# A change to a kernel

A Trainium2 kernel in Tile. Each change is traced through the code before it is run; then its result is given, and at the end why.

## The inputs

From the reference program:

~~~python
D_MODEL = 1024
BATCH = 1
SEQ = 512
DEPTH = 1
DEC_BATCH = 1
DEC_SEQ = 64
PAST_LEN = 512
CHUNK = 64
N_HEADS = 16
KV_HEADS = 4
HEAD_DIM = 64
GROUP = N_HEADS // KV_HEADS
WINDOW = 128
N_WIN_CHUNKS = WINDOW // CHUNK
BAND = WINDOW + CHUNK
CONV_W = 31
D_CONV = D_MODEL
D_FF = ((8 * D_MODEL // 3 + 255) // 256) * 256
NUM_BUCKETS = 32
MAX_DISTANCE = 128
EPS = 1e-6
NEG = -1e30
Q_W = N_HEADS * HEAD_DIM
KV_W = KV_HEADS * HEAD_DIM
IN_W = Q_W + 2 * KV_W + 2 * D_CONV + 2 * D_MODEL
kernel_name = "chunk_causal_hybrid_swa_conformer_step"
_drawn_inputs = setup_inputs
def setup_inputs(seed: int = 0) -> dict:
    key = jax.random.key(seed)
    ks = jax.random.split(key, 32)
    f32 = jnp.float32
    nrm = lambda k, s, sc: jax.random.normal(k, s, f32) * sc
    return {
        "x_prompt": nrm(ks[0], (BATCH, SEQ, D_MODEL), 1.0),
        "x_sample": nrm(ks[1], (DEC_BATCH, DEC_SEQ, D_MODEL), 1.0),
        "cache_k": nrm(ks[2], (DEPTH, DEC_BATCH, WINDOW, KV_HEADS, HEAD_DIM), 1.0),
        "cache_v": nrm(ks[3], (DEPTH, DEC_BATCH, WINDOW, KV_HEADS, HEAD_DIM), 1.0),
        "cache_conv": nrm(ks[4], (DEPTH, DEC_BATCH, CONV_W - 1, D_CONV), 0.5),
        "c_prompt": nrm(ks[5], (BATCH, D_MODEL), 1.0),
        "c_sample": nrm(ks[6], (DEC_BATCH, D_MODEL), 1.0),
        "rel_table": nrm(ks[7], (NUM_BUCKETS, N_HEADS), 0.5),
        "w_ada": nrm(ks[8], (DEPTH, D_MODEL, 6 * D_MODEL), 0.5 * D_MODEL ** -0.5),
        "b_ada": nrm(ks[9], (DEPTH, 6 * D_MODEL), 0.01),
        "norm1_g": 1.0 + nrm(ks[10], (DEPTH, D_MODEL), 0.02),
        "norm2_g": 1.0 + nrm(ks[11], (DEPTH, D_MODEL), 0.02),
        "w_in": nrm(ks[12], (DEPTH, D_MODEL, IN_W), D_MODEL ** -0.5),
        "sink": nrm(ks[13], (DEPTH, N_HEADS), 0.5),
        "w_attn_out": nrm(ks[14], (DEPTH, Q_W, D_MODEL), Q_W ** -0.5),
        "dw_w": nrm(ks[15], (DEPTH, CONV_W, D_CONV), CONV_W ** -0.5),
        "dw_b": nrm(ks[16], (DEPTH, D_CONV), 0.01),
        "conv_ln_g": 1.0 + nrm(ks[17], (DEPTH, D_CONV), 0.02),
        "conv_ln_b": nrm(ks[18], (DEPTH, D_CONV), 0.01),
        "w_conv_out": nrm(ks[19], (DEPTH, D_CONV, D_MODEL), D_CONV ** -0.5),
        "w_out": nrm(ks[20], (DEPTH, D_MODEL, D_MODEL), D_MODEL ** -0.5),
        "w_ffn_up": nrm(ks[21], (DEPTH, D_MODEL, 2 * D_FF), D_MODEL ** -0.5),
        "w_ffn_down": nrm(ks[22], (DEPTH, D_FF, D_MODEL), D_FF ** -0.5),
        "final_g": 1.0 + nrm(ks[23], (D_MODEL,), 0.02),
    }
def setup_inputs(seed=0):
    import zlib
    import numpy as np
    out = dict(_drawn_inputs(seed))
    spreads = {}
    factors = {'rel_table': 5.102,
     'b_ada': 3.868,
     'norm1_g': 2.773,
     'norm2_g': 8.0,
     'sink': 64.0,
     'dw_b': 8.0,
     'conv_ln_g': 23.231,
     'conv_ln_b': 46.683,
     'final_g': 8.078}
    for name, (base, spread) in spreads.items():
        noise = np.random.default_rng([zlib.crc32(name.encode()), seed]).standard_normal(out[name].shape)
        drawn = base * np.exp(spread * noise) if base else spread * noise
        out[name] = __import__('jax').numpy.asarray(drawn.astype(out[name].dtype))
    for name, factor in factors.items():
        out[name] = (out[name] * factor).astype(out[name].dtype)
    return out
~~~

## The kernel

This version passes the check below. Parts that the changes do not touch are left out, as marked.

~~~python
import math
from contextlib import ExitStack, contextmanager
import numpy as np
import concourse.bass as bass
import concourse.tile as tile
from concourse import mybir
from concourse._compat import with_exitstack
from concourse.masks import make_identity
F32 = mybir.dt.float32
BF16 = mybir.dt.bfloat16
F32R = mybir.dt.float32r
AF = mybir.ActivationFunctionType
ALU = mybir.AluOpType
PSUM = bass.MemoryType.PSUM
DRAM = bass.MemoryType.DRAM
P = 128
D = 1024
KT = D // P
NS = 64
NP = 512
NT = NS + NP
CA = 320
CB = NT - CA
HALF = ((0, CA), (CA, NT))
SEG = (((0, NS, 1), (NS, CA, 0)), ((CA, NT, 0),))
NCH = NT // 64
DFF = 2816
FT = DFF // P
CW = 31
HIST = CW - 1
ZW = HIST + NS + HIST + NP
YW = NT + HIST
EPS = 1e-6
WINDOW = 128
BAND = WINDOW + 64
NB_KEYS = WINDOW + NT
NBLK = NB_KEYS // 64
V_N1, V_N2, V_NF, V_LG, V_LB, V_DB, V_BA, V_DW, V_SK, V_CT = 0, 8, 16, 24, 32, 40, 48, 96, 344, 352
V_W = 368
SH1, SC1, GT1, SH2, SC2, GT2 = 0, 8, 16, 24, 32, 40
N_EARLY = 4
SIDE = 5
LOADS = (0, -1, 1, 2, 3, -2, 4, 5, 6, 7)
ROW_SH = (0,)
COL_SH = tuple(k for k in range(KT) if k not in ROW_SH)
ENG = mybir.EngineType
TAPS = [2, 1, 1]
N_GLU = [("g", i) if s == 0 else ("a", i) for i in range(8) for s in range(2)]
N_P0 = [("v", 0), ("k", 0)] + [("q", i) for i in range(4)]
N_P1 = [("v", 1), ("k", 1)] + [("q", 4 + i) for i in range(4)]
N_GA = [("ga", i) for i in range(8)]
N_GB = [("gb", i) for i in range(8)]
N_IN = N_GLU + N_P0 + N_P1 + N_GB[:N_EARLY] + N_GA + N_GB[N_EARLY:]
@with_exitstack
def layer_kernel(ctx: ExitStack, tc: tile.TileContext, a):
    nc = tc.nc
    cp = ctx.enter_context(tc.tile_pool(name="cp", bufs=1))
    ps = ctx.enter_context(tc.tile_pool(name="ps", bufs=1, space=PSUM))
    dr = ctx.enter_context(tc.tile_pool(name="dr", bufs=1, space=DRAM))
    def sb(shape, tag, dt=F32, bufs=1):
        return cp.tile(shape, dt, tag=tag, name=tag, bufs=bufs)
    def bank(tag):
        return ps.tile([P, 512], F32, tag=tag, name=tag)
    def bank2(tag):
        return ps.tile([P, 2, 512], F32, tag=tag, name=tag)
# ... lines 66 to 70 left out
    for g in range(2):
        t = sb([P, D], f"kv{2 + g}")
        (nc.vector if g else nc.gpsimd).memset(t, 0.0)
        nc.sync.dma_start(out=t[0:1], in_=a["crow"][:, D * g : D * g + D])
        crow.append(t)
    ident = sb([P, P], "ident")
    make_identity(nc, ident)
# ... lines 78 to 86 left out
    nc.vector.memset(epsc, EPS)
    def rstd_rows(out, sqs, n, mk, whole=True):
        c = {CA: 80, CB: 128}[n]
        m = n // c
        st = out[:c, 504 : 504 + m]
        rs = sb([P, 4], "rs", bufs=2)[:c, :m]
        dgs = []
        def zero():
            nc.tensor.matmul(st, lhsT=one1[:, :c], rhs=zc[0:1].to_broadcast([1, m]), start=True, stop=False)
        def add(sq, last):
            for j in range(m):
                nc.tensor.matmul(
                    st[:, j : j + 1], lhsT=sq[:, j * c : j * c + c], rhs=ones[:, 0:1], start=False, stop=last and j == m - 1
                )
        def root():
            nc.scalar.activation(out=rs, in_=st, func=AF.Sqrt, bias=epsc[:c])
            nc.vector.reciprocal(out=rs, in_=rs)
            dg = mk()[:c, :n].rearrange("p (j x) -> p j x", x=c)
            dgs.append(dg)
            for j in range(m):
                if j % 2:
                    nc.scalar.activation(out=dg[:, j], in_=ident[:c, :c], func=AF.Copy, scale=rs[:, j : j + 1])
                else:
                    nc.vector.tensor_scalar(out=dg[:, j], in0=ident[:c, :c], scalar1=rs[:, j : j + 1], scalar2=None, op0=ALU.mult)
        def spread():
            for j in range(m):
                nc.tensor.matmul(out[:, j * c : j * c + c], lhsT=one[:c], rhs=dgs[0][:, j], start=True, stop=True)
            return out[:, :n]
# ... lines 115 to 117 left out
        for i, sq in enumerate(sqs):
# ... lines 119 to 121 left out
    def shift_split(x, o, hi, lo, f, h):
        for s0, s1, g in SEG[h]:
            xs = x[:, s0 - o : s1 - o]
            nc.scalar.activation(out=hi[:, s0:s1], in_=xs, func=AF.Identity, bias=ada[:, f, g : g + 1])
            nc.vector.scalar_tensor_tensor(
                out=lo[:, s0:s1], in0=xs, scalar=ada[:, f, g : g + 1], in1=hi[:, s0:s1].bitcast(F32),
                op0=ALU.add, op1=ALU.subtract,
            )
    def vcol(o, i):
        return vec[:, o + i : o + i + 1]
# ... lines 132 to 141 left out
    DCH = ((0, 8), (8, 16), (16, 22))
# ... lines 143 to 146 left out
    for i, (key, _, nk) in enumerate(chunks):
# ... lines 148 to 153 left out
    RAW, SPL = 3, 4
    hold = {}
    def load_raw():
        i = state["raw"]
        key, src, nk = chunks[i]
        t = sb([P, KT, P], "wraw", bufs=RAW)
        nc.sync.dma_start(out=t[:, :nk], in_=src)
        raws[i] = t
        state["raw"] = i + 1
    def split_unit():
        i, key, k0, n = units[state["unit"]]
# ... lines 165 to 173 left out
        nc.scalar.copy(out=hi, in_=src)
        nc.gpsimd.tensor_sub(out=lo, in0=src, in1=hi.bitcast(F32))
        split[key, k0] = (hi, lo)
        state["unit"] += 1
    def weights(key, ahead=2):
        while state["unit"] <= min(len(units) - 1, last_unit[key] + ahead):
            split_unit()
        while state["raw"] < min(len(chunks), units[last_unit[key]][0] + 1 + RAW):
            load_raw()
        def w(k, whole=False):
            hi, lo = split[key, k // 4 * 4]
            return hi.rearrange("p k n -> p (k n)") if whole else (hi[:, k % 4], lo[:, k % 4])
        return w
    def mm3(out, w, k, xh, xl, first, last):
        hi, lo = w(k)
        nc.tensor.matmul(out, lhsT=hi, rhs=xh, start=first, stop=False)
        nc.tensor.matmul(out, lhsT=hi, rhs=xl, start=False, stop=False)
        nc.tensor.matmul(out, lhsT=lo, rhs=xh, start=False, stop=last)
    mmtags = {"l": ["m0", "m1"], "i": 0}
    def mmbank():
        l = mmtags["l"]
        mmtags["i"] += 1
        return bank(l[mmtags["i"] % len(l)])
    def gemm(key, xs, halves=(0, 1)):
        out = []
        for h in halves:
            w = weights(key, 1 + h)
            b = mmbank()
            n = HALF[h][1] - HALF[h][0]
            for k in range(KT):
                xh, xl = xs(k, h)
                mm3(b[:, :n], w, k, xh, xl, k == 0, k == KT - 1)
            out.append(b[:, :n])
        return out
    with tc.tile_pool(name="sp", bufs=1) as sp:
        def st(shape, tag, dt=F32, bufs=1):
            return sp.tile(shape, dt, tag=tag, name=tag, bufs=bufs)
# ... lines 211 to 224 left out
        def load_first(k0):
            for i in range(SIDE):
                nc.sync.dma_start(out=raws[i][:, k0 : k0 + 4], in_=a["w_in"][i][:, k0 : k0 + 4])
        def in_pair(tags):
            return tuple(sb([P, 4, P], t, F32R) for t in tags)
        def in_kv(j):
            t = sb([P, 2, 4, P], f"kv{j}", F32R)
            return t[:, 0], t[:, 1]
# ... lines 233 to 251 left out
        FULL = ((0, NS, 1), (NS, NT, 0))
        cdram = dr.tile([2, D], F32, tag="cdram", name="cdram")
# ... lines 254 to 260 left out
        ssum = sb([P, NT], "gbr0")
        rstd = sb([P, NT], "gbr2")
        def ada_cols(out, wt, cbt, dumps, gs=(0, 1)):
            for g in gs:
                nc.vector.scalar_tensor_tensor(
                    out=dumps[g], in0=wt, scalar=1.0, in1=cbt[:, g], op0=ALU.mult, op1=ALU.mult,
                    accum_out=out[:, g : g + 1],
                )
        def scales(which, src, bias, norm, k0, k1):
            for k in range(k0, k1):
                nc.vector.scalar_tensor_tensor(
                    out=sc_a[:, which, k], in0=src[:, k], scalar=bias[:, k : k + 1],
                    in1=vcol(norm, k).to_broadcast([P, 2]), op0=ALU.add, op1=ALU.mult,
                )
        def ada_col(k, i0, i1):
            if k in ROW_SH:
                return
            for i in range(i0, i1):
                nc.tensor.matmul(
                    cols[:, 2 * k : 2 * k + 2], lhsT=wat[k][1][:, i], rhs=ct[:, i], start=i == 0, stop=i == KT - 1
                )
        def make_t(k):
            for s0, s1, g in FULL:
                nc.vector.scalar_tensor_tensor(
                    out=xt[k][:, s0:s1], in0=xt[k][:, s0:s1], scalar=sc_a[:, 0, k, g : g + 1],
                    in1=rstd[:, s0:s1], op0=ALU.mult, op1=ALU.mult,
                )
        def shift(k):
            f = SH1 + k
            src = cols[:, 2 * k : 2 * k + 2]
            if k in ROW_SH:
                src = ada[:, f]
                ada_cols(src, wat[k][1], cb, dumps)
            nc.vector.tensor_scalar_add(out=ada[:, f], in0=src, scalar1=vcol(V_BA, f))
        def make_h(k):
            f = SH1 + k
            make_t(k)
            for s0, s1, g in FULL:
                nc.scalar.activation(
                    out=hh[k][:, s0:s1], in_=xt[k][:, s0:s1], func=AF.Identity, bias=ada[:, f, g : g + 1]
                )
            for s0, s1, g in FULL:
                nc.vector.scalar_tensor_tensor(
                    out=hl[k][:, s0:s1], in0=xt[k][:, s0:s1], scalar=ada[:, f, g : g + 1],
                    in1=hh[k][:, s0:s1].bitcast(F32), op0=ALU.add, op1=ALU.subtract,
                )
# ... lines 307 to 319 left out
        with tc.manual_schedule(engines={ENG.PE, ENG.DVE, ENG.Activation, ENG.Pool}):
            nc.scalar.activation(out=ct, in_=vec[:, V_CT : V_CT + 16].rearrange("p (k g) -> p k g", g=2), func=AF.Silu)
            nc.vector.tensor_scalar_add(out=bsc, in0=vec[:, V_BA + SC1 : V_BA + SC1 + 8], scalar1=1.0)
            def broadcast(g):
                t = bank2("cva" if g else "sa")
                for j in range(2):
                    nc.tensor.matmul(
                        t[:, j], lhsT=one, rhs=crow[g][:, 512 * j : 512 * j + 512], start=True, stop=True
                    )
                nc.scalar.activation(out=cb[:, g], in_=t.rearrange("p a b -> p (a b)"), func=AF.Silu)
# ... lines 330 to 350 left out
            def keep_up(n):
                for _ in range(n):
                    nc.tensor.matmul(idle, lhsT=zr.to_broadcast([P, P]), rhs=zr.to_broadcast([P, 512]), start=True, stop=True)
            keep_up(6)
            parts_ = [rstd_rows(outs[h], None, c1 - c0, lambda h=h: sb([P, CA], f"gbr{1 - h}" if h else "lsum"), False) for h, (c0, c1) in enumerate(HALF)]
# ... lines 356 to 363 left out
            for h, (c0, c1) in enumerate(HALF):
                nc.scalar.copy(out=rstd[:, c0:c1], in_=parts_[h][2]())
                split_unit()
                if h == 0:
# ... lines 368 to 374 left out
            keep_up(6)
            cva = bank2("cva")
            acc_a = [bank("m0"), bank("m1"), bank("s2"), cva[:, 0], cva[:, 1]]
            acc_b = [tails[:, j // 2, CB * (j % 2) : CB * (j % 2) + CB] for j in range(4)]
            accs = [[acc_a[t][:, :CA], acc_b[t] if t < len(acc_b) else None] for t in range(SIDE)]
            for k in range(KT):
                n = k + 1
                if n < KT:
# ... lines 383 to 385 left out
                    make_h(n)
                between = [(lambda i=i: ada_col(k + 2, i, i + 1)) for i in range(KT)] if k + 2 < KT else []
                for i in range(3):
                    kpass(k, i)
                for _ in range({1: 3, 2: 2}.get(k, 0)):
                    split_unit()
        nc.sync.dma_start(out=cdram.rearrange("g d -> (g d)").unsqueeze(0), in_=cb[0:1].rearrange("p g d -> p (g d)"))
    def hx(k, h):
        c0, c1 = HALF[h]
        return hh[k][:, c0:c1], hl[k][:, c0:c1]
    zt = [sb([P, ZW], f"z{i}") for i in range(8)]
    cc = sb([P, 8, HIST], "gbr1")
    nc.sync.dma_start(out=cc, in_=a["ccT"])
    for i in range(8):
        nc.gpsimd.tensor_copy(out=zt[i][:, 0:HIST], in_=cc[:, i])
        nc.gpsimd.memset(zt[i][:, HIST + NS : 2 * HIST + NS], 0.0)
    ncv = sb([P, 8, 2, HIST], "ncv")
    mid = ctx.enter_context(ExitStack())
    ap_ = mid.enter_context(tc.tile_pool(name="ap", bufs=1))
    def at(shape, tag, dt=F32, bufs=1):
        return ap_.tile(shape, dt, tag=tag, name=tag, bufs=bufs)
    Z_P = 2 * HIST + NS
    sgs = {}
    def evac_g(h, b):
        c0, c1 = HALF[h]
        if h == 0:
            sgs[0] = at([P, NT], "sv")
        nc.scalar.activation(out=sgs[0][:, c0:c1], in_=b, func=AF.Sigmoid)
    def evac_a(i, h, b):
        z, s = zt[i], sgs[0]
        if h == 0:
            nc.vector.tensor_mul(out=z[:, HIST : HIST + NS], in0=b[:, :NS], in1=s[:, :NS])
            nc.vector.tensor_mul(out=z[:, Z_P : Z_P + CA - NS], in0=b[:, NS:CA], in1=s[:, NS:CA])
            nc.gpsimd.tensor_copy(out=ncv[:, i, 1], in_=z[:, NS : NS + HIST])
        else:
            nc.vector.tensor_mul(out=z[:, Z_P + CA - NS : ZW], in0=b, in1=s[:, CA:NT])
            nc.gpsimd.tensor_copy(out=ncv[:, i, 0], in_=z[:, ZW - HIST : ZW])
            if i:
                pending.append(i)
    pending, active = [], []
    cvtags = {"l": ["cva", "sa"]}
    def run_bg(n):
        for _ in range(n):
            while pending and len(active) < len(cvtags["l"]):
                used = [c[2] for c in active]
                tag = [t for t in cvtags["l"] if t not in used]
                if not tag:
                    break
                active.append([pending.pop(0), 0, tag[0]])
            if not active:
                return
            c = active.pop(0)
            conv_tap(*c)
            c[1] += 1
            if c[1] < CW:
                active.append(c)
    cvt = {}
    done = []
    def conv_done(i, acc):
        nc.scalar.copy(out=zt[i][:, 0:NS], in_=acc[:, 0:NS])
        nc.scalar.copy(out=zt[i][:, NS:NT], in_=acc[:, NS + HIST : YW])
        done.append(i)
        if len(done) == 2:
            ln["sum"] = sb([P, NT], "lsum")
            nc.gpsimd.tensor_add(out=ln["sum"], in0=zt[done[0]][:, :NT], in1=zt[i][:, :NT])
        elif len(done) > 2:
            nc.gpsimd.tensor_add(out=ln["sum"], in0=ln["sum"], in1=zt[i][:, :NT])
    ln = {}
    def conv_tap(i, j, tag):
        if j == 0:
            cvt[i] = bank2(tag)
        acc = cvt[i].rearrange("p a b -> p (a b)")[:, :YW]
        src = zt[i][:, j : j + YW]
        w = vcol(V_DW, i * CW + j)
        if j == 0:
            nc.vector.tensor_scalar(out=acc, in0=src, scalar1=w, scalar2=vcol(V_DB, i), op0=ALU.mult, op1=ALU.add)
        else:
            nc.vector.scalar_tensor_tensor(out=acc, in0=src, scalar=w, in1=acc, op0=ALU.mult, op1=ALU.add)
        if j == CW - 1:
            conv_done(i, acc)
    pbg = []
    def run_pbg(n):
        for _ in range(min(n, len(pbg))):
            pbg.pop(0)()
    def pool_tap(i, j):
        src = zt[i][:, j : j + YW]
        w = vcol(V_DW, i * CW + j)
        if j == 0:
            cvt[i] = sb([P, YW], "gbr0")
            nc.scalar.activation(out=cvt[i], in_=src, func=AF.Identity, scale=w, bias=vcol(V_DB, i))
            return
        t = at([P, YW], ("ph", "pl")[j % 2])
        nc.scalar.activation(out=t, in_=src, func=AF.Copy, scale=w)
        nc.gpsimd.tensor_add(out=cvt[i], in0=cvt[i], in1=t)
        if j == CW - 1:
            conv_done(i, cvt[i])
# ... lines 482 to 485 left out
    rb = bank("s2")
    nc.tensor.matmul(rb[0:16, 0:256], lhsT=tab, rhs=oneh, start=True, stop=True)
    rbs = at([16, 255], "bias1", bufs=2)
    nc.scalar.mul(rbs, rb[0:16, 0:255], -1.0)
    rbd = dr.tile([16, 64 * 255], F32, tag="rbd", name="rbd")
    nc.sync.dma_start(
        out=rbd.rearrange("h (q r) -> h q r", r=255),
        in_=rbs.unsqueeze(1).to_broadcast([16, 64, 255]),
    )
    pbg.extend([(lambda t=t: pool_tap(0, t)) for t in range(CW)])
    for t in range(SIDE):
        for h in range(2):
            if accs[t][h] is None:
                continue
            if t % 2:
                evac_a(t // 2, h, accs[t][h])
            else:
                evac_g(h, accs[t][h])
    def proj(kind, i, halves=(0, 1)):
        for h in halves:
            b = gemm(("in", N_IN.index((kind, i))), hx, (h,))[0]
            if kind == "g":
                evac_g(h, b)
            elif kind == "a":
                evac_a(i, h, b)
            elif kind == "k":
                evac_k(i, h, b)
            elif kind == "v":
                evac_v(i, h, b)
            elif kind == "q":
                evac_q(i, h, b)
            else:
                j = i // 2 if kind == "ga" else gbs(i)
                if h == 0 and i % 2 == 0 and (kind == "ga" or i >= N_EARLY):
                    sigs[j] = sb([P, 2, NT], f"kv{j}")
                c0, c1 = HALF[h]
                o = sigs[j][:, i % 2, c0:c1] if j in sigs else None
                if kind == "gb" and i < N_EARLY:
                    if h == 0:
                        gbr[i] = sb([P, YW], f"gbr{i}") if i < 3 else at([P, NT], "sv")
                    nc.scalar.copy(out=gbr[i][:, c0:c1], in_=b)
                elif kind == "ga":
                    nc.scalar.copy(out=o, in_=b)
                else:
                    nc.scalar.activation(out=o, in_=b, func=AF.Sigmoid)
    sigs, gbr = {}, {}
    def gbs(i):
        return 4 + (i // 2 + 2) % 4
    mmtags["l"] = ["m0", "m1", "s2", "s3"]
    proj(*N_GLU[SIDE - 1], (1,))
    for t in N_GLU[SIDE:]:
        proj(*t)
        run_bg(7)
        run_pbg(3)
    ko = sb([P, 2, 192], "ko")
    vo = sb([P, 2, 192], "vo")
    ckv = sb([P, 2, 2, P], "ckv")
    nc.sync.dma_start(out=ckv, in_=a["ckv"])
    nc.sync.dma_start(out=a["o_cache"], in_=a["ckv_tail"])
    qh = [sb([P, NCH, 4, 64], f"qa{p}", F32R) for p in range(2)]
    ql = [sb([P, NCH, 4, 64], f"qa{2 + p}", F32R) for p in range(2)]
    kh, kl, vh, vl = ([None, None] for _ in range(4))
    nsink = at([P, 8], "nsink")
    nc.vector.tensor_scalar_mul(nsink, vec[:, V_SK : V_SK + 8], -1.0)
    def load_bias(p):
        out = []
        for u in range(2):
            t = at([P, 2, BAND], f"bias{u}", bufs=2)
            for i in range(2):
                for s in range(2):
                    hd = (2 * p + s) * 4 + 2 * u + i
                    src = rbd[hd, 63 : 63 + 254 * 64].rearrange("(q r) -> q r", r=254)[:, :BAND]
                    nc.sync.dma_start(out=t[64 * i : 64 * i + 64, s], in_=src)
            out.append(t)
        return out
    def kv_store(p):
        kh[p] = sb([P, 2, NB_KEYS], f"kv{4 * p}", F32R)
        kl[p] = sb([P, 2, NB_KEYS], f"kv{4 * p + 1}", F32R)
        vh[p] = sb([P, NBLK, P], f"kv{4 * p + 2}", F32R)
        vl[p] = sb([P, NBLK, P], f"kv{4 * p + 3}", F32R)
        for t in (kh[p], kl[p]):
            nc.gpsimd.memset(t[0:64, 1].bitcast(F32), 0.0)
            nc.gpsimd.memset(t[64:128, 0].bitcast(F32), 0.0)
        for t in (vh[p], vl[p]):
            nc.gpsimd.memset(t[0:64, :, 64:128].bitcast(F32), 0.0)
            nc.gpsimd.memset(t[64:128, :, 0:64].bitcast(F32), 0.0)
        put_k(p, ckv[:, 0, p], 0)
        put_v(p, ckv[:, 1, p].rearrange("p (j d) -> p j d", d=64), 0, 2, compact=True)
    def put_k(p, src, c0):
        n = src.shape[-1]
        for s in range(2):
            r = slice(64 * s, 64 * s + 64)
            dst = kh[p][r, s, c0 : c0 + n]
            nc.scalar.copy(out=dst, in_=src[r])
            nc.vector.tensor_sub(out=kl[p][r, s, c0 : c0 + n], in0=src[r], in1=dst.bitcast(F32))
    def put_v(p, src, b0, n, compact=False):
        for s in range(2):
            r = slice(64 * s, 64 * s + 64)
            x = src[r] if compact else src[r, :, 64 * s : 64 * s + 64]
            dst = vh[p][r, b0 : b0 + n, 64 * s : 64 * s + 64]
            nc.scalar.copy(out=dst, in_=x)
            nc.vector.tensor_sub(out=vl[p][r, b0 : b0 + n, 64 * s : 64 * s + 64], in0=x, in1=dst.bitcast(F32))
    def evac_kv_out(t, p, h, b):
        if h == 0:
            nc.scalar.copy(out=t[:, p, 0:64], in_=b[:, 0:64])
        else:
            nc.scalar.copy(out=t[:, p, 64:192], in_=b[:, CB - 128 : CB])
    def evac_k(p, h, b):
        put_k(p, b, WINDOW + HALF[h][0])
        evac_kv_out(ko, p, h, b)
    vds = {}
    def evac_v(p, h, b):
        if h == 0:
            vds[0] = at([P, NCH, 2, 64], "sv")
        vd = vds[0]
        c0, c1 = HALF[h][0] // 64, HALF[h][1] // 64
        nc.scalar.copy(
            out=vd[:, c0:c1],
            in_=b.rearrange("p (c t) -> p c t", t=64).unsqueeze(2).to_broadcast([P, c1 - c0, 2, 64]),
        )
        evac_kv_out(vo, p, h, b)
        for c in range(c0, c1, 4):
            late.append(lambda c=c, n=min(4, c1 - c): turn_v(p, vd, c, n))
    late = []
    def turn_v(p, vd, c, n):
        t = bank("s3")
        for x in range(n):
            nc.tensor.transpose(t[:, x * P : (x + 1) * P], vd[:, c + x].rearrange("p a b -> p (a b)"), ident)
        put_v(p, t[:, : n * P].rearrange("p (c x) -> p c x", x=P), 2 + c, n)
    def evac_q(j, h, b):
        p, i = j // 4, j % 4
        c0, c1 = HALF[h]
        src = b.rearrange("p (c t) -> p c t", t=64)
        dh = qh[p][:, c0 // 64 : c1 // 64, i]
        nc.scalar.activation(out=dh, in_=src, func=AF.Copy, scale=-0.125)
        nc.vector.scalar_tensor_tensor(
            out=ql[p][:, c0 // 64 : c1 // 64, i], in0=src, scalar=-0.125, in1=dh.bitcast(F32),
            op0=ALU.mult, op1=ALU.subtract,
        )
    def chunk_range(ch):
        b0 = 0 if ch == 0 else max(3, ch)
        j0 = 0 if ch <= 0 else max(0, 3 - ch)
        return b0, j0
    biases, sps, probs, pts = {}, {}, {}, {}
    def scores(p, ch, u):
        b0, j0 = chunk_range(ch)
        n = (3 - j0) * 64
        o = j0 * 64
        s = bank("s2")
        sv = s[:, : 2 * n].rearrange("p (s k) -> p s k", s=2)
        k0 = b0 * 64
        lh = qh[p][:, ch, 2 * u : 2 * u + 2].rearrange("p a b -> p (a b)")
        ll = ql[p][:, ch, 2 * u : 2 * u + 2].rearrange("p a b -> p (a b)")
        nc.tensor.matmul(sv, lhsT=lh, rhs=kh[p][:, :, k0 : k0 + n], start=True, stop=False)
        nc.tensor.matmul(sv, lhsT=ll, rhs=kh[p][:, :, k0 : k0 + n], start=False, stop=False)
        nc.tensor.matmul(sv, lhsT=lh, rhs=kl[p][:, :, k0 : k0 + n], start=False, stop=True)
        nm = at([P, 2], "nm", bufs=4)
        den = at([P, 2], "den", bufs=4)
        e = at([P, 2, BAND + 1], f"e{u}")
        nc.vector.tensor_copy(out=e[:, :, BAND], in_=nsink[:, 4 * p + 2 * u : 4 * p + 2 * u + 2])
        for x in range(2):
            c = 4 * p + 2 * u + x
            nc.vector.tensor_tensor_reduce(
                out=e[:, x, o:BAND], in0=sv[:, x], in1=biases[p][u][:, x, o:BAND], scale=1.0,
                scalar=nsink[:, c : c + 1], op0=ALU.add, op1=ALU.min, accum_out=nm[:, x : x + 1],
            )
            nc.scalar.activation(
                out=e[:, x, o:], in_=e[:, x, o:], func=AF.Exp, scale=-1.0,
                bias=nm[:, x : x + 1], accum_out=den[:, x : x + 1],
            )
        probs[u] = (e, den)
    def normalise(p, ch, u):
        _, j0 = chunk_range(ch)
        e, den = probs[u]
        pn = at([P, 3, 2, 64], "pn", bufs=2)
        nc.vector.reciprocal(out=den, in_=den)
        for x in range(2):
            nc.gpsimd.tensor_scalar(
                out=pn[:, j0:3, x], in0=e[:, x, j0 * 64 : BAND].rearrange("p (j t) -> p j t", t=64),
                scalar1=den[:, x : x + 1], scalar2=0.0, op0=ALU.mult, op1=ALU.add,
            )
        probs[u] = pn
    def transposes(p, ch, u):
        _, j0 = chunk_range(ch)
        if u == 0:
            pts[0] = bank2("sa").rearrange("p a b -> p (a b)")[:, : 3 * 256].rearrange("p (j u x) -> p j u x", u=2, x=P)
        for j in range(j0, 3):
            nc.tensor.transpose(pts[0][:, j, u], probs[u][:, j].rearrange("p a b -> p (a b)"), ident)
    def parts(ch):
        _, j0 = chunk_range(ch)
        pt = pts[0]
        ph = at([P, 3, 2, P], "ph", F32R)
        pl = at([P, 3, 2, P], "pl", F32R)
        nc.scalar.copy(out=ph[:, j0:3], in_=pt[:, j0:3])
        nc.vector.tensor_sub(out=pl[:, j0:3], in0=pt[:, j0:3], in1=ph[:, j0:3].bitcast(F32))
        return ph, pl
    def values(p, ch, ph, pl):
        b0, j0 = chunk_range(ch)
        o = bank("s3")[:, :256]
        for j in range(j0, 3):
            blk = b0 + j - j0
            hi = ph[:, j].rearrange("p u x -> p (u x)")
            lo = pl[:, j].rearrange("p u x -> p (u x)")
            nc.tensor.matmul(o, lhsT=vh[p][:, blk], rhs=hi, start=j == j0, stop=False)
            nc.tensor.matmul(o, lhsT=vh[p][:, blk], rhs=lo, start=False, stop=False)
            nc.tensor.matmul(o, lhsT=vl[p][:, blk], rhs=hi, start=False, stop=j == 2)
        src = o.rearrange("p (i t) -> p i t", t=64)
        nc.scalar.copy(out=qh[p][:, ch], in_=src)
        nc.vector.tensor_sub(out=ql[p][:, ch], in0=src, in1=qh[p][:, ch].bitcast(F32))
    kv_store(0)
    kv_store(1)
    mmtags["l"] = ["m0", "m1", "s2"]
    for t in N_P0:
        proj(*t)
        if late and t[0] != "v":
            late.pop(0)()
        run_bg(6)
        run_pbg(2)
    mmtags["l"] = ["m0", "m1"]
    cvtags["l"] = ["cva"]
    while any(c[2] == "sa" for c in active):
        run_bg(1)
    run_pbg(len(pbg))
    fill = [(kind, i, (h,)) for kind, i in N_P1 + N_GB[:N_EARLY] + N_GA for h in range(2)]
    for p in range(2):
        biases[p] = load_bias(p)
    steps = [(p, ch, u) for p in range(2) for ch in range(NCH) for u in range(2)]
    rest = [j for j, st_ in enumerate(steps) if st_[2]]
    free = len(steps) - len(fill)
    gaps = [rest[(2 * j + 1) * len(rest) // (2 * free)] for j in range(free)]
    pv = {}
    with tc.manual_schedule(engines={ENG.PE, ENG.DVE, ENG.Activation, ENG.Pool}):
        for j, (p, ch, u) in enumerate(steps):
            last = steps[j - 1] if j else None
            job = fill.pop(0) if j not in gaps else None
            if job:
                weights(("in", N_IN.index(job[:2])), 1 + job[2][0])
            scores(p, ch, u)
            run_bg(TAPS[0])
            normalise(p, ch, u)
            if job:
                proj(*job)
            run_bg(TAPS[1 + u])
            if late and j > 1 and u == 0:
                late.pop(0)()
            if last:
                transposes(*last)
                if last[2]:
                    pv[0] = last[:2] + parts(last[1])
            if u == 1 and j > 1:
                values(*pv.pop(0))
        proj("gb", N_EARLY, (0,))
        transposes(*steps[-1])
        pv[0] = steps[-1][:2] + parts(steps[-1][1])
        proj("gb", N_EARLY, (1,))
        values(*pv.pop(0))
    for i in range(N_EARLY):
        j = gbs(i)
        if i % 2 == 0:
            sigs[j] = sb([P, 2, NT], f"kv{j}")
        nc.scalar.activation(out=sigs[j][:, i % 2], in_=gbr[i][:, :NT], func=AF.Sigmoid)
    nc.sync.dma_start(out=a["o_k"], in_=ko)
    nc.sync.dma_start(out=a["o_v"], in_=vo)
    nc.sync.dma_start(out=a["o_conv"], in_=ncv)
    run_pbg(len(pbg))
    mid.close()
    with tc.tile_pool(name="lp", bufs=1) as lp:
        def lt(shape, tag, dt=F32, bufs=1):
            return lp.tile(shape, dt, tag=tag, name=tag, bufs=bufs)
        cb2 = lt([P, 2, D], "cb2")
        nc.sync.dma_start(out=cb2.rearrange("p g d -> p (g d)"),
                            in_=cdram.rearrange("g d -> (g d)").partition_broadcast(P))
        dump2 = lt([P, D], "dump2", BF16)
        ada_todo = []
        for j, f in enumerate([GT1 + k for k in range(8)] + [SH2 + k for k in range(8)] + [SC2 + k for k in range(8)] + [GT2 + k for k in range(8)]):
            ada_todo.append((KT + len(ROW_SH) + j, f))
        def ada_bg():
            j, f = ada_todo.pop(0)
            t = lt([P, D], "wat2", bufs=2)
            nc.sync.dma_start(out=t, in_=a["w_ada_n"][j])
            ada_cols(ada[:, f], t, cb2, [dump2, dump2])
            nc.vector.tensor_scalar_add(out=ada[:, f], in0=ada[:, f], scalar1=vcol(V_BA, f))
        mmtags["l"] = ["m0", "m1", "s2", "s3"]
        def ln_mean():
            mu = bank2("sa")
            for h, (c0, c1) in enumerate(HALF):
                nc.tensor.matmul(mu[:, h, : c1 - c0], lhsT=ones, rhs=ln["sum"][:, c0:c1], start=True, stop=True)
            ln["mu"] = mu
        def ln_center(i):
            for h, (c0, c1) in enumerate(HALF):
                nc.vector.tensor_sub(out=zt[i][:, c0:c1], in0=zt[i][:, c0:c1], in1=ln["mu"][:, h, : c1 - c0])
            q = lt([P, NT], "ltmp", bufs=2) if 0 < i < 7 else sb([P, NT], "lsum" if i == 0 else "gbr0")
            nc.scalar.activation(out=q, in_=zt[i][:, :NT], func=AF.Square)
            if i % 7 == 0:
                ln.setdefault("sq", []).append(q)
            else:
                nc.gpsimd.tensor_add(out=ln["sq"][0], in0=ln["sq"][0], in1=q)
        def ln_rstd():
            var = bank2("cva")
            ln["r"] = [
                rstd_rows(var[:, h], [t[:, c0:c1] for t in ln["sq"]], c1 - c0, lambda: lt([P, NT], "ltmp", bufs=2))
                for h, (c0, c1) in enumerate(HALF)
            ]
        ch_, cl_ = [None] * 8, [None] * 8
        def ln_out(i):
            ch_[i], cl_[i] = sb([P, NT], f"h{i}", F32R), sb([P, NT], f"h{8 + i}", F32R)
            z = zt[i][:, :NT]
            for h, (c0, c1) in enumerate(HALF):
                nc.vector.tensor_mul(out=z[:, c0:c1], in0=z[:, c0:c1], in1=ln["r"][h])
            g = lt([P, NT], "ltmp", bufs=2)
            nc.scalar.activation(out=g, in_=z, func=AF.Sigmoid, scale=vcol(V_LG, i), bias=vcol(V_LB, i))
            nc.vector.tensor_scalar(out=z, in0=z, scalar1=vcol(V_LG, i), scalar2=vcol(V_LB, i), op0=ALU.mult, op1=ALU.add)
            nc.vector.tensor_mul(out=g, in0=g, in1=z)
            nc.scalar.copy(out=ch_[i], in_=g)
            nc.vector.tensor_sub(out=cl_[i], in0=g, in1=ch_[i].bitcast(F32))
        def att(k, h):
            p, i = k // 4, k % 4
            c0, c1 = HALF[h]
            return qh[p][:, c0 // 64 : c1 // 64, i], ql[p][:, c0 // 64 : c1 // 64, i]
        while pending or active:
            run_bg(1)
        ln_mean()
        for n in range(N_EARLY + 1, 8):
            proj("gb", n)
        for n in range(8):
            ln_center(n)
        ln_rstd()
        for n in range(8):
            b = gemm(("ao", n), att)
            g = sigs[n // 2][:, n % 2]
            nc.scalar.activation(out=g, in_=g, func=AF.Sigmoid)
            for h, (c0, c1) in enumerate(HALF):
                nc.vector.tensor_mul(out=g[:, c0:c1], in0=b[h], in1=g[:, c0:c1])
            ln_out(n)
        for _ in range(8):
            ada_bg()
        def cx(k, h):
            c0, c1 = HALF[h]
            return ch_[k][:, c0:c1], cl_[k][:, c0:c1]
        mq = [sb([P, 4, NT], f"qa{i}", F32R) for i in range(4)]
        mh = [mq[k // 4][:, k % 4] for k in range(8)]
        ml = [mq[2 + k // 4][:, k % 4] for k in range(8)]
        def in_kv(j, part):
            if part == 0:
                kvw[j] = [sb([P, 2, 4, P], f"kv{2 * j + x}", F32R) for x in range(2)]
            return kvw[j][0][:, part], kvw[j][1][:, part]
        kvw = {}
        for j in range(4):
            for part in range(2):
                hold[("wo", 2 + j), 4 * part] = lambda j=j, part=part: in_kv(j, part)
        for n in range(8):
            b = gemm(("co", n), cx)
            ya = sigs[n // 2][:, n % 2]
            g = sigs[gbs(n)][:, n % 2]
            for h, (c0, c1) in enumerate(HALF):
                nc.vector.tensor_mul(out=g[:, c0:c1], in0=b[h], in1=g[:, c0:c1])
                m = lt([P, CA], "ltmp", bufs=2)
                nc.vector.tensor_add(out=m[:, : c1 - c0], in0=ya[:, c0:c1], in1=g[:, c0:c1])
                nc.scalar.copy(out=mh[n][:, c0:c1], in_=m[:, : c1 - c0])
                nc.vector.tensor_sub(out=ml[n][:, c0:c1], in0=m[:, : c1 - c0], in1=mh[n][:, c0:c1].bitcast(F32))
            for _ in range(3):
                ada_bg()
        scales(1, ada[:, SC2 : SC2 + 8], one[:, 0:8], V_N2, 0, 8)
    fp = ctx.enter_context(tc.tile_pool(name="fp", bufs=1))
    def ft(shape, tag, dt=F32, bufs=1):
        if tag.startswith("gbr"):
            return sb(shape, tag, dt)
        return fp.tile(shape, dt, tag=tag, name=tag, bufs=bufs)
    xtags = [f"fx{16 + j}" for j in range(4)] + ["gbr0", "gbr1", "gbr2", "f21"]
    for j in range(2):
        for part in range(2):
            tg = xtags[4 * j + 2 * part : 4 * j + 2 * part + 2]
            hold[("wo", 6 + j), 4 * part] = lambda tg=tg: tuple(ft([P, 4, P], t, F32R) for t in tg)
    x1 = []
    for k in range(8):
        t = sb([P, NT], f"z{k}")
        nc.sync.dma_start(out=t, in_=a["xT"][:, k])
        x1.append(t)
    def mx(k, h):
        c0, c1 = HALF[h]
        return mh[k][:, c0:c1], ml[k][:, c0:c1]
    def residual(n, h, b, kind, ssq, base=None):
        c0, c1 = HALF[h]
        for s0, s1, g in SEG[h]:
            nc.vector.scalar_tensor_tensor(
                out=x1[n][:, s0:s1], in0=b[:, s0 - c0 : s1 - c0], scalar=ada[:, kind + n, g : g + 1],
                in1=x1[n][:, s0:s1], op0=ALU.mult, op1=ALU.add,
            )
        q = sb([P, CA], ("ko", "vo")[h]) if n == 0 else ft([P, CA], "sq", bufs=3)
        nc.scalar.activation(out=q[:, : c1 - c0], in_=x1[n][:, c0:c1], func=AF.Square)
        if n % 7 == 0:
            ssq.append(q)
        else:
            nc.gpsimd.tensor_add(out=ssq[0][:, : c1 - c0], in0=ssq[0][:, : c1 - c0], in1=q[:, : c1 - c0])
    def half_rstd(h, ssq, tag):
        n = HALF[h][1] - HALF[h][0]
        return rstd_rows(bank(tag), [t[:, :n] for t in ssq], n, lambda: sb([P, CA], "lsum"))
    h2 = [sb([P, NT], f"h{i}", F32R) for i in range(16)]
    def make_h2(k, h, r):
        c0, c1 = HALF[h]
        x = ft([P, CA], "xh", bufs=2)
        for s0, s1, g in SEG[h]:
            nc.vector.scalar_tensor_tensor(
                out=x[:, s0 - c0 : s1 - c0], in0=x1[k][:, s0:s1], scalar=sc_a[:, 1, k, g : g + 1],
                in1=r[:, s0 - c0 : s1 - c0], op0=ALU.mult, op1=ALU.mult,
            )
        shift_split(x, c0, h2[k], h2[8 + k], SH2 + k, h)
# ... lines 893 to 902 left out
    def h2x(k, h):
        c0, c1 = HALF[h]
        return h2[k][:, c0:c1], h2[8 + k][:, c0:c1]
    fparts = []
    kvf = {}
    def halves(t):
        return [t[:, :CA], t[:, CA:NT]]
    for i in range(FT):
# ... lines 911 to 920 left out
        elif i < 20:
            t = ft([P, 2, CA], f"fx{i}", F32R)
            fparts.append([[t[:, x], kvf[2 * (i - 16) + x][:, 2 * NT :]] for x in range(2)])
        else:
            fparts.append([halves(ft([P, NT], t, F32R)) for t in xtags[2 * i - 36 : 2 * i - 34]])
    for i in range(FT):
        sil = []
        for h, b in enumerate(gemm(("fg", i), h2x)):
            n = HALF[h][1] - HALF[h][0]
            s = ft([P, CA], "tmp", bufs=3)[:, :n]
            nc.scalar.activation(out=s, in_=b, func=AF.Silu)
            sil.append(s)
        for h, b in enumerate(gemm(("fu", i), h2x)):
            s = sil[h]
            nc.vector.tensor_mul(out=s, in0=b, in1=s)
            nc.scalar.copy(out=fparts[i][0][h], in_=s)
            nc.vector.tensor_sub(out=fparts[i][1][h], in0=s, in1=fparts[i][0][h].bitcast(F32))
    def in_h(j):
        return tuple(sb([P, 4, P], f"h{2 * j + x}", F32R) for x in range(2))
    dn = [(u[1], u[2], u[3]) for u in units if u[1][0] == "fd" and u[1][1] > 0]
    for j, (key, k0, n) in enumerate(dn):
        hold[key, k0] = lambda j=j % 8, n=n: tuple(t[:, :n] for t in in_h(j))
    ssqs = [[], []]
    def down(n, h, ws, k0=0, k1=FT):
        for k in range(k0, k1):
            j = k // 8
            c0, c1 = HALF[h]
            mm3(accs[h][:, : c1 - c0], ws[j], k - 8 * j, fparts[k][0][h], fparts[k][1][h], k == 0, k == FT - 1)
# ... lines 949 to 951 left out
        for h, (c0, c1) in enumerate(HALF):
# ... lines 953 to 955 left out
    accs = [mmbank(), mmbank()]
    rst = [rstd_rows(bank(("cva", "sa")[h]), None, c1 - c0, lambda: ft([P, CA], "xh", bufs=2), False)
           for h, (c0, c1) in enumerate(HALF)]
    def stats(h, i):
        n = HALF[h][1] - HALF[h][0]
        rst[h][0](ssqs[h][i][:, :n], i == 1)
    with tc.manual_schedule(engines={ENG.PE, ENG.DVE, ENG.Activation, ENG.Pool}):
        nc.scalar.activation(out=sb([P, 4], "rs", bufs=2)[:, 0:1], in_=ssqs[0][0][:, 0:1], func=AF.Sqrt)
        down(7, 0, ws)
        residual(7, 0, accs[0][:, :CA], GT2, ssqs[0])
        stats(0, 0)
        down(7, 1, ws, 0, 4)
# ... lines 968 to 970 left out
        down(7, 1, ws, 4, 9)
        r = rst[0][2]()
        for k in range(8):
            nc.vector.scalar_tensor_tensor(
                out=x1[k][:, :CA], in0=x1[k][:, :CA], scalar=vcol(V_NF, k), in1=r, op0=ALU.mult, op1=ALU.mult,
            )
            nc.sync.dma_start(out=a["o_y"][:, k, :CA], in_=x1[k][:, :CA])
        for k in range(5, 7):
            nc.scalar.activation(out=x1[k][:, CA:], in_=x1[k][:, CA:], func=AF.Copy, scale=vcol(V_NF, k))
        down(7, 1, ws, 9, FT)
        residual(7, 1, accs[1][:, :CB], GT2, ssqs[1])
        stats(1, 1)
        rst[1][1]()
        r = rst[1][2]()
        y = sb([P, 8, CB], "qa1")
        rc = ft([P, CA], "xh", bufs=2)[:, :CB]
        nc.scalar.copy(out=rc, in_=r)
        for k in range(5, 7):
            nc.gpsimd.tensor_mul(out=y[:, k], in0=x1[k][:, CA:], in1=rc)
        for k in (0, 1, 2, 3, 4, 7):
            nc.vector.scalar_tensor_tensor(
                out=y[:, k], in0=x1[k][:, CA:], scalar=vcol(V_NF, k), in1=r, op0=ALU.mult, op1=ALU.mult,
            )
            for k0, k1 in {0: [(0, 1)], 2: [(1, 3), (5, 7)], 4: [(3, 5)], 7: [(7, 8)]}.get(k, []):
                nc.sync.dma_start(out=a["o_y"][:, k0:k1, CA:], in_=y[:, k0:k1])
def rel_buckets():
    rel = np.arange(256, dtype=np.int64) - (WINDOW + 63)
    nb, max_exact = 16, 8
    n = np.abs(rel)
    nf = np.maximum(n, 1).astype(np.float32)
    large = max_exact + (
        np.log(nf / np.float32(max_exact)) / np.float32(math.log(128 / max_exact)) * np.float32(nb - max_exact)
    ).astype(np.int32)
    large = np.minimum(large, nb - 1)
    return np.where(rel > 0, nb, 0) + np.where(n < max_exact, n, large)
def kernel(**inputs):
    import concourse.bacc as bacc
    from concourse.bass_utils import run_bass_kernel_spmd
    x = {k: np.asarray(v) for k, v in inputs.items()}
    cat = np.concatenate
    cont = np.ascontiguousarray
    def tiles(w):
        k, n = w.shape
        return cont(w.reshape(k // P, P, n // P, P).transpose(2, 1, 0, 3))
    def cols(v):
        return v.reshape(-1, P).T
# ... lines 1017 to 1022 left out
    order = []
    for kind, i in N_IN:
        order.append(qcols[P * i : P * i + P] if kind == "q" else start[kind] + P * i + np.arange(P))
    w_in_t = tiles(w_in[:, cat(order)])
    w_up = x["w_ffn_up"][0]
# ... lines 1028 to 1054 left out
    ckv_tail = cat([ck[64:].reshape(64, 256), cv[64:].reshape(64, 256)], axis=1)
    onehot = (rel_buckets()[None, :] == np.arange(32)[:, None]).astype(np.float32)
    arrays = {
        "vec": vec, "crow": c.reshape(1, 2 * D), "xT": xT, "w_ada_k": w_ada_k, "w_ada_n": w_ada_n,
# ... lines 1059 to 1070 left out
    for k, v in arrays.items():
        aps[k] = nc.dram_tensor(k, v.shape, mybir.dt.from_np(v.dtype), kind="ExternalInput").ap()
    for k, s in outs.items():
        aps[k] = nc.dram_tensor(k, s, F32, kind="ExternalOutput").ap()
# ... lines 1075 to 1079 left out
    tail = np.asarray(r["o_cache"])
    def kv(o, old):
        t = np.asarray(o).transpose(2, 1, 0).reshape(192, 4, 64)
        new_s = cat([old.reshape(64, 4, 64), t[:64]], axis=0)
        return cont(t[64:])[None, None], new_s[None, None]
# ... lines 1085 to 1091 left out
~~~

## The check

Each version is built for the chip and then run in the instruction-level simulator with its race detector on. The run must end, and the outputs must be finite and agree with the reference within bounds. A version can fail by a data race, a semaphore race, a deadlock, NaN or inf, wrong values, a read of memory that it has not written, or a refusal by the build. The simulator fills memory that was never written with NaN and refuses most reads of bytes that still belong to an earlier tile. Tile gives a tile its slot at its first write; tiles of one tag take their slots in the order in which the code first writes them, while other ready work may be reordered; a deadlock over slots is found when the kernel is built.

## Change 1, to the kernel above

~~~diff
--- before.py
+++ after.py
@@ -1,5 +1,5 @@
 import math
-from contextlib import ExitStack, contextmanager
+from contextlib import ExitStack
 import numpy as np
 import concourse.bass as bass
 import concourse.tile as tile
@@ -44,7 +44,8 @@
 ROW_SH = (0,)
 COL_SH = tuple(k for k in range(KT) if k not in ROW_SH)
 ENG = mybir.EngineType
-TAPS = [2, 1, 1]
+TAPS = (2, 1, 1)
+EARLY = 8
 N_GLU = [("g", i) if s == 0 else ("a", i) for i in range(8) for s in range(2)]
 N_P0 = [("v", 0), ("k", 0)] + [("q", i) for i in range(4)]
 N_P1 = [("v", 1), ("k", 1)] + [("q", 4 + i) for i in range(4)]
@@ -424,8 +425,8 @@
                 pending.append(i)
     pending, active = [], []
     cvtags = {"l": ["cva", "sa"]}
-    def run_bg(n):
-        for _ in range(n):
+    def run_bg(n, first=None):
+        for x in range(n):
             while pending and len(active) < len(cvtags["l"]):
                 used = [c[2] for c in active]
                 tag = [t for t in cvtags["l"] if t not in used]
@@ -434,6 +435,8 @@
                 active.append([pending.pop(0), 0, tag[0]])
             if not active:
                 return
+            if first and x % 3 < 2:
+                active.sort(key=lambda c: c[2] != first)
             c = active.pop(0)
             conv_tap(*c)
             c[1] += 1
@@ -503,7 +506,10 @@
                 evac_g(h, accs[t][h])
     def proj(kind, i, halves=(0, 1)):
         for h in halves:
-            b = gemm(("in", N_IN.index((kind, i))), hx, (h,))[0]
+            products(kind, i, h)()
+    def products(kind, i, h):
+        b = gemm(("in", N_IN.index((kind, i))), hx, (h,))[0]
+        def out():
             if kind == "g":
                 evac_g(h, b)
             elif kind == "a":
@@ -528,6 +534,7 @@
                     nc.scalar.copy(out=o, in_=b)
                 else:
                     nc.scalar.activation(out=o, in_=b, func=AF.Sigmoid)
+        return out
     sigs, gbr = {}, {}
     def gbs(i):
         return 4 + (i // 2 + 2) % 4
@@ -605,13 +612,14 @@
         )
         evac_kv_out(vo, p, h, b)
         for c in range(c0, c1, 4):
-            late.append(lambda c=c, n=min(4, c1 - c): turn_v(p, vd, c, n))
+            late.append(lambda wait=False, c=c, n=min(4, c1 - c): turn_v(p, vd, c, n, wait))
     late = []
-    def turn_v(p, vd, c, n):
+    def turn_v(p, vd, c, n, wait):
         t = bank("s3")
         for x in range(n):
             nc.tensor.transpose(t[:, x * P : (x + 1) * P], vd[:, c + x].rearrange("p a b -> p (a b)"), ident)
-        put_v(p, t[:, : n * P].rearrange("p (c x) -> p c x", x=P), 2 + c, n)
+        put = lambda: put_v(p, t[:, : n * P].rearrange("p (c x) -> p c x", x=P), 2 + c, n)
+        return put if wait else put()
     def evac_q(j, h, b):
         p, i = j // 4, j % 4
         c0, c1 = HALF[h]
@@ -695,14 +703,14 @@
     kv_store(0)
     kv_store(1)
     mmtags["l"] = ["m0", "m1", "s2"]
+    cvtags["l"] = ["cva"]
     for t in N_P0:
         proj(*t)
         if late and t[0] != "v":
             late.pop(0)()
-        run_bg(6)
+        run_bg(6, "sa")
         run_pbg(2)
     mmtags["l"] = ["m0", "m1"]
-    cvtags["l"] = ["cva"]
     while any(c[2] == "sa" for c in active):
         run_bg(1)
     run_pbg(len(pbg))
@@ -721,29 +729,34 @@
             if job:
                 weights(("in", N_IN.index(job[:2])), 1 + job[2][0])
             scores(p, ch, u)
-            run_bg(TAPS[0])
+            run_bg(TAPS[0] - (j < EARLY))
             normalise(p, ch, u)
-            if job:
-                proj(*job)
+            out = products(*job[:2], *job[2]) if job else None
             run_bg(TAPS[1 + u])
-            if late and j > 1 and u == 0:
-                late.pop(0)()
+            turned = late.pop(0)(True) if late and j > 1 and u == 0 else None
             if last:
                 transposes(*last)
                 if last[2]:
                     pv[0] = last[:2] + parts(last[1])
             if u == 1 and j > 1:
                 values(*pv.pop(0))
+            if turned:
+                turned()
+            if out:
+                out()
         proj("gb", N_EARLY, (0,))
         transposes(*steps[-1])
         pv[0] = steps[-1][:2] + parts(steps[-1][1])
         proj("gb", N_EARLY, (1,))
         values(*pv.pop(0))
-    for i in range(N_EARLY):
-        j = gbs(i)
-        if i % 2 == 0:
-            sigs[j] = sb([P, 2, NT], f"kv{j}")
-        nc.scalar.activation(out=sigs[j][:, i % 2], in_=gbr[i][:, :NT], func=AF.Sigmoid)
+        for i in range(N_EARLY):
+            j = gbs(i)
+            if i % 2 == 0:
+                sigs[j] = sb([P, 2, NT], f"kv{j}")
+            nc.scalar.activation(out=sigs[j][:, i % 2], in_=gbr[i][:, :NT], func=AF.Sigmoid)
+        for i in range(8):
+            g = sigs[i // 2][:, i % 2]
+            nc.scalar.activation(out=g, in_=g, func=AF.Sigmoid)
     nc.sync.dma_start(out=a["o_k"], in_=ko)
     nc.sync.dma_start(out=a["o_v"], in_=vo)
     nc.sync.dma_start(out=a["o_conv"], in_=ncv)
@@ -774,12 +787,13 @@
         def ln_center(i):
             for h, (c0, c1) in enumerate(HALF):
                 nc.vector.tensor_sub(out=zt[i][:, c0:c1], in0=zt[i][:, c0:c1], in1=ln["mu"][:, h, : c1 - c0])
-            q = lt([P, NT], "ltmp", bufs=2) if 0 < i < 7 else sb([P, NT], "lsum" if i == 0 else "gbr0")
+            tag = {0: "lsum", 4: "gbr1", 5: "gbr2", 7: "gbr0"}.get(i)
+            q = sb([P, NT], tag) if tag else lt([P, NT], "ltmp", bufs=2)
             nc.scalar.activation(out=q, in_=zt[i][:, :NT], func=AF.Square)
-            if i % 7 == 0:
+            if i in (0, 4, 7):
                 ln.setdefault("sq", []).append(q)
             else:
-                nc.gpsimd.tensor_add(out=ln["sq"][0], in0=ln["sq"][0], in1=q)
+                (nc.gpsimd if i > 4 else nc.vector).tensor_add(out=ln["sq"][-1], in0=ln["sq"][-1], in1=q)
         def ln_rstd():
             var = bank2("cva")
             ln["r"] = [
@@ -813,7 +827,6 @@
         for n in range(8):
             b = gemm(("ao", n), att)
             g = sigs[n // 2][:, n % 2]
-            nc.scalar.activation(out=g, in_=g, func=AF.Sigmoid)
             for h, (c0, c1) in enumerate(HALF):
                 nc.vector.tensor_mul(out=g[:, c0:c1], in0=b[h], in1=g[:, c0:c1])
             ln_out(n)
@@ -983,14 +996,15 @@
         rst[1][1]()
         r = rst[1][2]()
         y = sb([P, 8, CB], "qa1")
-        rc = ft([P, CA], "xh", bufs=2)[:, :CB]
-        nc.scalar.copy(out=rc, in_=r)
-        for k in range(5, 7):
-            nc.gpsimd.tensor_mul(out=y[:, k], in0=x1[k][:, CA:], in1=rc)
         for k in (0, 1, 2, 3, 4, 7):
             nc.vector.scalar_tensor_tensor(
                 out=y[:, k], in0=x1[k][:, CA:], scalar=vcol(V_NF, k), in1=r, op0=ALU.mult, op1=ALU.mult,
             )
+            if k == 0:
+                rc = ft([P, CA], "xh", bufs=2)[:, :CB]
+                nc.scalar.copy(out=rc, in_=r)
+                for j in range(5, 7):
+                    nc.gpsimd.tensor_mul(out=y[:, j], in0=x1[j][:, CA:], in1=rc)
             for k0, k1 in {0: [(0, 1)], 2: [(1, 3), (5, 7)], 4: [(3, 5)], 7: [(7, 8)]}.get(k, []):
                 nc.sync.dma_start(out=a["o_y"][:, k0:k1, CA:], in_=y[:, k0:k1])
 def rel_buckets():
~~~

### Trace

1. The diff in order.
 - The `contextmanager` import goes; `TAPS` becomes a tuple; `EARLY = 8` is new.
 - `run_bg(n, first=None)` may sort `active` by tag (PSUM "cva"/"sa").
 - `proj` is divided into `products` (matmuls into m0/m1/...) and a returned `out` (evacuation).
 - `turn_v` gains `wait`; its evacuation of bank s3 can be deferred.
 - `cvtags["l"] = ["cva"]` moves before the `N_P0` loop, which calls `run_bg(6, "sa")`.
 - The attention loop uses fewer early taps and moves `turned()` and `out()` to the end of a step.
 - The gate sigmoids (kv6, kv7 from gbr0..2/sv, then kv0..3 in place) enter the manual region; the one in the "ao" loop is removed.
 - `ln_center` uses tags lsum, gbr1, gbr2, gbr0 and makes three partial sums.
 - In the tail, `rc` and the two Pool multiplies come after the k = 0 Vector op.

2. Names. `products` closes over `kind, i, h, b`, so the deferred `out` sees its own job. `sigs`, `gbr`, `gbs` are assigned in the enclosing function before the first call of `proj`. `products(*job[:2], *job[2])` with `job[2] = (h,)` gives three arguments. `late` holds `lambda wait=False, c=c, n=...`, so `(True)` binds `wait` and `()` keeps the old behaviour. No printed line uses `contextmanager`; the left-out lines cannot be checked for it.

3. Can the conv bookkeeping stall or give "sa" to two users? GLU: `N_GLU[5:]` has 11 items, 7 taps each, 77 taps. Conv 1 takes cva and conv 2 takes sa; after 62 taps both are finished, then conv 3 (cva) and conv 4 (sa) share 15 taps, 8 and 7. In `N_P0` each call makes x = 0..5; x = 0, 1, 3, 4 are sorted with "sa" first. After x = 1 the list is [cva, sa], so x = 2 takes cva: 4 sa and 2 cva. Six calls give 24 sa taps, 7 + 24 = 31, so conv 4 ends in the last call; conv 3 has about 20. `len(active) < len(cvtags["l"])` with one tag admits nothing while anything is active, so no new "sa" conv begins. If one were left, `while any(c[2] == "sa" for c in active)` finishes it before `transposes` first writes "sa" at j = 1.

4. Do taps still finish? Seven Vector convs make 217 taps; 113 are issued before the attention loop, leaving 104. The loop issues 36 steps × 4 − 8 = 136. `while pending or active: run_bg(1)` also covers a shortage before `ln_mean`. Each conv's own taps stay in order 0..30, and `done` only changes the order of a sum. Nothing there can lose a tap.

5. The job count: `fill` is 12 + 8 + 16 = 36 and `steps` is 2·9·2 = 36, so `free` is 0 and `gaps` empty; every step has a job. j = 0, 1 are v1, 2, 3 are k1, 4..11 are q4..q7, 12..19 are gb0..3, 20..35 are ga0..7.

6. Does deferring `out` starve a bank? Tags alternate m0, m1. Step j writes one, and its reader is queued at the end of step j; the same bank is next written at j + 2. On TensorE the wait of j + 2 is for Scalar or Vector work queued two steps earlier, whose own inputs are matmuls already queued. No cycle arises.

7. Does the weight pipeline now wait on something later? `weights(..., 1 + h)` stands at the top of the step as before, and the call inside `gemm` uses the same ahead, so it adds no split. Assuming `SPL` = 4 is the slot count of split units (split_unit is partly left out), the split at the top of step j reuses a unit whose last reader is the gemm of j − 1 at the latest. That gemm waits for the evacuation of j − 3. All of it precedes on each queue.

8. Bank s3 has one slot, shared by `turn_v` and `values`. Could `values` come between the transposes and `turned()`? `turned` is made only for `u == 0`; `values` runs only for `u == 1`. At j = 2: transposes into s3, `transposes(*last)` into sa, `parts`, then `turned()` reads s3. At j = 3 `values` takes s3 and waits for work already queued. The order is free of a cycle.

9. Is deferred data there before its readers? v1 half 0 is evacuated at the end of j = 0 and appends c = 0 (n = 4) and c = 4 (n = 1); half 1 at j = 1 appends c = 5 (n = 4). They are popped at j = 2, 4, 6. The first `values` of p = 1 is at j = 21. k1 is written by the end of j = 3, q7 by j = 11; `scores(1, 0, 0)` is at j = 18. "sv" is rewritten by gb3 at j = 18, after the last turn at j = 6. All precede.

10. The ga tiles: `sigs[0]` (kv0 = `kh[0]`) is first written at j = 20, and `scores(0, 8, 1)` was j = 17. kv2 (`vh[0]`) is written at j = 28; `values` of (0, 8) was j = 19. Moving the allocation into `out` only delays these writes.

11. The moved sigmoids. gb0..3 go to `gbs` = 6, 6, 7, 7, tags kv6/kv7 (`vh[1]`, `vl[1]`), placed after the final `values(*pv.pop(0))`. Scalar waits for TensorE there, and TensorE waits for nothing of that kind. The sources gbr0..2 and sv were fully written by j = 19. `sigs[0..3]` are complete after ga7 half 1 at the end of j = 35, so the eight in-place sigmoids have inputs; with the "ao" line removed, sigmoid is applied exactly once. The "co" loop reads `sigs[gbs(n)]` (4..7), which the loop over `sigs[i // 2]`, 0..3, never touches. `mid.close()` still follows the read of sv.

12. `ln_center`: i = 0 appends lsum; i = 1, 2, 3 add to it on Vector; i = 4 appends gbr1; i = 5 (gbr2) and i = 6 (ltmp) add on Pool into `sq[-1]`, now the gbr1 tile; i = 7 appends gbr0. Sums {0..3}, {4, 5, 6}, {7} cover all eight once. Everything is fp32 in SBUF, legal on either engine. gbr1/gbr2 were freed by the sigmoids of step 11, and [P, NT] fits beside the [P, YW] already used under those tags. The later gbr claims by `hold[("wo", 6 + j)]` are set after this block.

13. Does `rstd_rows` accept three lists? `for i, sq in enumerate(sqs)` walks any length; lines 119–121 are left out, so the `last` rule is unseen. `add` uses `start=False` always after `zero`, so the third list accumulates. The Trainium skill's PSUM page says `last_mm` has no effect on hardware; how the simulator treats a `stop` is not stated there.

14. The tail: `rc` is taken at k = 0, the Pool multiplies write `y[:, 5]` and `y[:, 6]`, and the transfer `(5, 7)` is issued at k = 2, later in code. `x1[5][:, CA:]` was last changed by `residual(7, ...)` only for index 7 and by the earlier Scalar copies. Third use of "xh" waits for the half-0 diagonal, read long before. Vector and Scalar both read `r` in one bank; as tile accesses they are serialised by tracking.

15. Weighing. No slot cycle, missing write or double use came out. The riskiest new access is the delayed read of s3 by `turned()`, closed by its `u == 0` against `if u == 1 and j > 1`. Residual doubt sits in unseen lines: the removed import and the loop in `rstd_rows`. The forecast is a pass.

Verdict before the run: it passes the check (chance of passing: 86 in 100).

### Result

The version passed the check.

## Why change 1 passed

A near version produced NaN or inf:

~~~text
output 0 (1, 512, 1024): relative error nan (under 2e-2 is asked for); farthest at (0, 256, 0): nan for 3.6667661666870117; 32768 of 524288 elements are not finite
output 1 (1, 64, 1024): relative error 3.747e-06 (under 2e-2 is asked for); farthest at (0, 45, 886): 13.435503005981445 for 13.435790061950684
output 2 (1, 1, 128, 4, 64): relative error 2.360e-06 (under 2e-2 is asked for); farthest at (0, 0, 17, 0, 13): 9.22566032409668 for 9.225726127624512
output 3 (1, 1, 128, 4, 64): relative error 2.392e-06 (under 2e-2 is asked for); farthest at (0, 0, 100, 0, 57): 11.48690128326416 for 11.486974716186523
[cut]
~~~

From that version to this one:

~~~diff
--- before.py
+++ after.py
@@ -1,4 +1,4 @@
 import math
-from contextlib import ExitStack, contextmanager
+from contextlib import ExitStack
 import numpy as np
 import concourse.bass as bass
@@ -1004,6 +1004,6 @@
                 rc = ft([P, CA], "xh", bufs=2)[:, :CB]
                 nc.scalar.copy(out=rc, in_=r)
-                for k in range(5, 7):
-                    nc.gpsimd.tensor_mul(out=y[:, k], in0=x1[k][:, CA:], in1=rc)
+                for j in range(5, 7):
+                    nc.gpsimd.tensor_mul(out=y[:, j], in0=x1[j][:, CA:], in1=rc)
             for k0, k1 in {0: [(0, 1)], 2: [(1, 3), (5, 7)], 4: [(3, 5)], 7: [(7, 8)]}.get(k, []):
                 nc.sync.dma_start(out=a["o_y"][:, k0:k1, CA:], in_=y[:, k0:k1])
~~~

The place where the near version breaks is the tail loop of change 1. Two Pool multiplies now stand inside `for k in (0, 1, 2, 3, 4, 7)`, between the Vector write of `y[:, 0]` and the lookup `.get(k, [])` that chooses which slices of `y` are stored. In this version the inner loop is `for j in range(5, 7)`, so `k` is still 0 at the lookup and `(0, 1)` is sent to `a["o_y"]`.

The near version differs there only in naming the inner variable `k`, in `for k in range(5, 7)` and in the multiply under it. By Python's rule the inner loop rebinds the outer name: after it `k` is 6, the dictionary has no key 6, and the store of block 0 over `CA:` is never issued. The outer loop then sets `k` to 1 and goes on normally.

The message fits exactly. CB is 576 − 320 = 256 tokens and a block is 128 channels: 256 × 128 = 32768 elements not finite. Prompt token 256 is where the second half starts (320 − 64), channel 0 where block 0 starts. The simulator fills unwritten memory with NaN; the other outputs printed agree. The import line in the same diff has no part in this. The deciding rule is Python's, applied to the printed lines; the NaN comes from the checker's stated fill.

On a chip. No chip run of this version is shown, and a pass in the simulator leaves that open.

The trace in hindsight. No step reached the deciding point: step 14 traces the tail's transfers, including `(5, 7)`, but never asks which value `k` holds at the lookup. Step 4 is false: "36 steps × 4 − 8 = 136". `TAPS[0]` and one of `TAPS[1 + u]` give 2 + 1 = 3 taps a step, so 108 − 8 = 100. Of the 104 taps left, 4 remain after the attention loop; `while pending or active: run_bg(1)` issues them, a line step 4 did cite, so its close stands. Step 7 rested on an assumed meaning of `SPL`, step 13 on left-out lines of `rstd_rows`. The pass settles, for this check, the doubts about the import and the three-part sum.

To carry over. When a change moves a Python loop into another loop's body, check that its variable does not rebind the outer one before a later line, here the store lookup, uses it; then count that every output slice is still stored.
